# A change to a kernel

A Trainium2 kernel in raw Bass. Each change is traced through the code before it is run; then its result is given, and at the end why.

## The inputs

From the reference program:

~~~python
D_MODEL = 1024
BATCH = 1
SEQ = 512
DEPTH = 2
DEC_BATCH = 8
DEC_SEQ = 1
PAST_LEN = 1024
PAGE_SIZE = 128
N_EVEN = (DEPTH + 1) // 2
N_ODD = DEPTH // 2
A_WIDTH = D_MODEL // 2
DH_A = 128
H_A = A_WIDTH // DH_A
DK_B = 128
DV_B = 128
H_B = (D_MODEL // 2) // DK_B
PROJ_SPLITS = (A_WIDTH, 2 * A_WIDTH, 3 * A_WIDTH, 3 * A_WIDTH + H_B * DK_B,
               3 * A_WIDTH + 2 * H_B * DK_B, 3 * A_WIDTH + 2 * H_B * DK_B + H_B * DV_B)
N_PROJ = 3 * A_WIDTH + 2 * H_B * DK_B + 2 * H_B * DV_B
DILATED = ((128, 1), (512, 4), (2048, 16))
W_MAX = 2048
Q_BLOCK = 128
NUM_BUCKETS = 32
MAX_DISTANCE = 2048
HGRN_CHUNK = 64
POOL_WINDOWS = (2, 4, 8, 16)
POOL_GROUP = D_MODEL // 4
POOL_KEEP = 15
N_GROUPS = 4
EXPERTS_PER_GROUP = 8
N_EXPERTS = 32
TOP_K = 2
D_EXPERT = 512
MOE_BLOCK = 128
MOE_BLOCK_SMALL = 8
EPS = 1e-6
kernel_name = 'hybrid_dilated_hgrn2_pool_hmoe_step'
_drawn_inputs = setup_inputs
def setup_inputs(seed: int = 0) -> dict:
    key = jax.random.key(seed)
    ks = jax.random.split(key, 23)
    f32 = jnp.float32
    l_buf = min(W_MAX, PAST_LEN)
    def nrm(k, shape, scale):
        return jax.random.normal(k, shape, f32) * scale
    return {
        'x_prompt': nrm(ks[0], (BATCH, SEQ, D_MODEL), 1.0),
        'x_sample': nrm(ks[1], (DEC_BATCH, DEC_SEQ, D_MODEL), 1.0),
        'cache_win_k': nrm(ks[2], (N_EVEN, DEC_BATCH, l_buf, H_A, DH_A), 1.0),
        'cache_win_v': nrm(ks[3], (N_EVEN, DEC_BATCH, l_buf, H_A, DH_A), 1.0),
        'state_hgrn': nrm(ks[4], (N_EVEN, DEC_BATCH, H_B, DK_B, DV_B), 0.3),
        'state_pool': nrm(ks[5], (N_ODD, DEC_BATCH, POOL_KEEP, D_MODEL), 1.0),
        'rel_bias': nrm(ks[6], (NUM_BUCKETS, H_A), 0.5),
        'norm_mix': 1.0 + nrm(ks[7], (DEPTH, D_MODEL), 0.05),
        'norm_ffn': 1.0 + nrm(ks[8], (DEPTH, D_MODEL), 0.05),
        'norm_final': 1.0 + nrm(ks[9], (D_MODEL,), 0.05),
        'w_in': nrm(ks[10], (N_EVEN, D_MODEL, N_PROJ), D_MODEL ** -0.5),
        'w_out': nrm(ks[11], (N_EVEN, A_WIDTH + H_B * DV_B, D_MODEL), (A_WIDTH + H_B * DV_B) ** -0.5),
        'hgrn_lb': nrm(ks[12], (N_EVEN + 1, H_B * DK_B), 0.5),
        'hgrn_gnorm': 1.0 + nrm(ks[13], (N_EVEN, DV_B), 0.05),
        'pool_w': nrm(ks[14], (N_ODD, len(POOL_WINDOWS), POOL_GROUP, POOL_GROUP), POOL_GROUP ** -0.5),
        'pool_scale': 1.0 + nrm(ks[15], (N_ODD, D_MODEL), 0.05),
        'moe_wg_group': nrm(ks[16], (DEPTH, D_MODEL, N_GROUPS), D_MODEL ** -0.5),
        'moe_bg_group': nrm(ks[17], (DEPTH, N_GROUPS), 0.01),
        'moe_wg_exp': nrm(ks[18], (DEPTH, D_MODEL, N_EXPERTS), D_MODEL ** -0.5),
        'moe_bg_exp': nrm(ks[19], (DEPTH, N_EXPERTS), 0.01),
        'moe_w1': nrm(ks[20], (DEPTH, N_EXPERTS, D_MODEL, D_EXPERT), D_MODEL ** -0.5),
        'moe_w3': nrm(ks[21], (DEPTH, N_EXPERTS, D_MODEL, D_EXPERT), D_MODEL ** -0.5),
        'moe_w2': nrm(ks[22], (DEPTH, N_EXPERTS, D_EXPERT, D_MODEL), D_EXPERT ** -0.5),
    }
def setup_inputs(seed=0):
    import zlib
    import numpy as np
    out = dict(_drawn_inputs(seed))
    spreads = {}
    factors = {'moe_bg_group': 3.428, 'moe_bg_exp': 2.817}
    for name, (base, spread) in spreads.items():
        noise = np.random.default_rng([zlib.crc32(name.encode()), seed]).standard_normal(out[name].shape)
        drawn = base * np.exp(spread * noise) if base else spread * noise
        out[name] = __import__('jax').numpy.asarray(drawn.astype(out[name].dtype))
    for name, factor in factors.items():
        out[name] = (out[name] * factor).astype(out[name].dtype)
    return out
~~~

## The kernel

This version passes the check below. Parts that the changes do not touch are left out, as marked.

~~~python
from contextlib import ExitStack
import numpy as np
import concourse.bass as bass
from concourse import mybir
ALU = mybir.AluOpType
ACT = mybir.ActivationFunctionType
F32 = mybir.dt.float32
I32 = mybir.dt.int32
U32 = mybir.dt.uint32
AX = mybir.AxisListType
P = 128
D = 1024
KC = D // P
SEQ = 512
NT = SEQ // P
NB = 8
TILES = NT + 1
TOK = SEQ + NB
HEADS = 4
# ... lines 20 to 23 left out
NG = 4
EPG = 8
NE = 32
FE = 512
FC = FE // P
CAP = 64
NOV = 2 * TOK // (CAP + 1)
YROWS = TOK
NOWHERE = 4096
PAIRS = NE // 2
# ... lines 34 to 36 left out
PIECE = 4096
ZEROS = 4096
RING = 6
# ... lines 40 to 44 left out
KEEP = 15
# ... lines 46 to 50 left out
def shape_constants():
# ... lines 52 to 54 left out
    def columns(dist):
        dist = np.asarray(dist)
        ok = dist >= 0
        d = np.where(ok, dist, 0)
        mult = sum(((d % s == 0) & (d <= w) & ok).astype(np.int32) for w, s in BRANCHES)
        out = np.zeros((BUCKETS + 1, len(d)), np.float32)
        out[bucket(d), np.arange(len(d))] = mult > 0
        out[BUCKETS] = np.where(mult > 0, np.log(np.maximum(mult, 1)), NEG)
        return out
# ... lines 64 to 83 left out
    for g, w in enumerate(WINDOWS):
        own = ((s <= t) & (t - s < w)).astype(np.float32)
        before = (P + t - s < w).astype(np.float32)
# ... lines 87 to 97 left out
def build(nc, a, outs, consts):
# ... lines 99 to 105 left out
    with ExitStack() as ctx:
        ring = ctx.enter_context(nc.sbuf_tensor("ring", [P, RING, PIECE], F32))
        ARENA = 28600
        arena = ctx.enter_context(nc.sbuf_tensor("arena", [P, ARENA], F32))
        ps = ctx.enter_context(nc.psum_tensor("ps", [P, 8, 512], F32))
        def sem(name):
            return ctx.enter_context(nc.semaphore(name))
        def at(lo, *shape):
            n = int(np.prod(shape))
            assert lo + n <= ARENA, (lo, shape)
            v = arena[:, lo:lo + n]
            if len(shape) == 1:
                return v
            names = "abcd"[:len(shape)]
            return v.rearrange(f"p ({' '.join(names)}) -> p {' '.join(names)}",
                               **{k: s for k, s in zip(names, shape)})
# ... lines 122 to 162 left out
        kprod = [at(lo, AW) for lo in (13920, 14440)]
# ... lines 164 to 172 left out
        wl = [[ring[:, RB[i], 512 * j:512 * (j + 1)] for j in range(3)] for i in range(2)]
        q16 = [ring[:, RB[i], 1536:2048] for i in range(2)]
        k16 = [ring[:, RB[i], 2048:2560] for i in range(2)]
        qc = [ring[:, RB[i], 2560:3072] for i in range(2)]
        kdT = [ring[:, RB[i], 3072:3584] for i in range(2)]
        lexp = ring[:, RB[0], 3584:4096]
        smask = ring[:, RB[1], 3584:4096].rearrange("p (a b) -> p a b", a=4)
# ... lines 180 to 185 left out
        oyst = ring[:, 5, 0:D]
        OVER_SLOT = (2, 3, 4)
# ... lines 188 to 191 left out
        gat = [ring[:, t // 2, (t % 2) * 2 * D:(t % 2 + 1) * 2 * D].rearrange("p (k d) -> p k d", k=2) for t in range(NT)]
        gat.append(at(2048, 2, D))
        ogat = [ring[:, 2 + t // 2, (t % 2) * 2 * D:(t % 2 + 1) * 2 * D].rearrange("p (k d) -> p k d", k=2) for t in range(TILES)]
        htile = at(14400, KC, P)
        wr = at(15424, 2, KC, NG + NE)
        rbias = at(16000, 2, NG + NE)
        xgT = at(16072, KC, 2 * CAP)
        sg = at(17096, FE)
        hact = at(17608, FE)
        hactT = at(26900, FC, 2 * CAP)
        gain = [at(18120, D)]
        gain_of_router, gain_of_rows = [at(19144 + 2 * KC * i, 2, KC) for i in range(2)]
        R = 20168
        lg = at(R, TILES, NG + NE)
# ... lines 206 to 212 left out
        g4 = at(R + 425, TILES, NG)
# ... lines 214 to 216 left out
        sel = at(R + 485, TILES, NG, EPG)
# ... lines 218 to 233 left out
        ovf = at(R + 1701, NOV)
# ... lines 235 to 237 left out
        oblock = at(O + 640, TILES, 2, NOV)
        ogoes = at(O + 800, TILES, 2, NOV)
        oweighs = at(O + 960, TILES, 2, NOV)
        above = at(O + 1120, TILES, 2, NOV + 1)
# ... lines 242 to 245 left out
        oxslot = at(O + 1640, NOV).bitcast(U32)
        oyslot = at(O + 1656, NOV).bitcast(U32)
        ogslot = at(O + 1672, NOV)
        osecond = at(O + 1688, NOV)
        assert THR * NE <= 288 and NOV <= 24 and CAP > NOV and PAIRS == 16
        poolc = at(22216, 3, len(WINDOWS), P)
        poolstate = at(22216 + 1536, 2, len(WINDOWS), NB)
        prev = at(23816, D)
        mixT = at(24840, KC, P)
# ... lines 255 to 261 stand in the diff
        tri = at(C + 256, P)
        NSMALL = CAP + THR + TILES + NE + 2 * TILES
        small = at(C + 384, NSMALL)
        iota64 = small[:, 0:CAP]
# ... lines 266 to 274 left out
        tables = [at(lo, NOV + 1).bitcast(I32) for lo in (M + 20, M + 40)]
# ... lines 276 to 279 left out
        assert M + 80 < ARENA and NOV + 1 <= 20
# ... lines 281 to 338 left out
        state_stored = sem("state_stored")
# ... lines 340 to 358 left out
        wo_done = sem("wo_done")
# ... lines 360 to 391 left out
        over_gat = [sem(f"over_gat{l}") for l in range(2)]
        pool_in = sem("pool_in")
        mix_done = sem("mix_done")
# ... lines 395 to 401 stand in the diff
        xT_ready = sem("xT_ready")
        h_done = sem("h_done")
        silu_ready = sem("silu_ready")
# ... lines 405 to 407 left out
        y_done = sem("y_done")
# ... lines 409 to 412 left out
        over_step = [sem(f"over_step{l}") for l in range(2)]
# ... lines 414 to 420 left out
        QB, FB, IB, QA, KA, VA, GB = range(7)
        COLUMN = {QA: 0, KA: 1, VA: 2, QB: 3, FB: 4, IB: 5, GB: 6}
        SLOT_OF = {QB: 0, VA: 1, IB: 2, FB: 3, QA: 4, KA: 5, GB: 0}
        TURNED_PARTS = (QB, FB, QA, KA)
# ... lines 425 to 428 left out
        UNIT = {what: u for u, what in enumerate(PLAN)}
# ... lines 430 to 443 left out
        def step_at(s):
            first = 2 * UNIT[VA, 0] - 1
            dense = first + 2 * NT - 1
            if first <= s < dense and (s - first) % 2 == 0:
                return (s - first) // 2
# ... lines 449 to 460 left out
        def row_at(s):
            first = 2 * UNIT[GB, 3]
            return s - first if first <= s < first + TILES else None
        def stage_at(s):
            first = 2 * UNIT[QB, 0]
            return ((s - first) // 8, (s - first) % 8) if first <= s < first + 8 * HEADS else None
        def update_at(s):
            first = 2 * (SAMPLE0 + 2)
            return s - first if first <= s < first + NB else None
        QUERIES_AT = 2 * UNIT[KA, 0] + 1
# ... lines 471 to 478 stand in the diff
        stv = ring[:, STATE_SLOT, :].rearrange("p (b h v) -> p b h v", b=NB, h=HEADS)
        xp = a["x_prompt"].rearrange("b (t p) d -> p (b t) d", p=P)
        xs = a["x_sample"].rearrange("b t d -> (b t) d")
# ... lines 482 to 485 left out
        def pair_rows(name, layer, i):
            return a[name][layer, bass.ds(2 * i, 2), :, :].rearrange("a (p k) f -> p a (k f)", p=P)
# ... lines 488 to 496 left out
        def _(sp):
            def project_weights(c):
                col = COLUMN[c] * AW
                s = SLOT_OF[c]
                sp.dma_start(w1v[:, s], a["w_in"][0, :, col:col + AW].rearrange(
# ... lines 502 to 508 left out
            def spread_rows(b):
                sp.dma_start(ivb[b % 4], i_rows[b:b + 1, :].partition_broadcast(P).rearrange("p a d -> p (a d)")).then_inc(iv_in, 16)
            def cache(name, half, slot):
                for b in range(NB // 2):
                    src = a[name][0, half * NB // 2 + b].rearrange("r h d -> r (h d)")
                    dst = kvv[:, slot, b]
                    for to, of in ((dst[:, 0, :], src[PAST - P:PAST, :]),
                                   (dst[0:96, 1, :], src[512:893:4, :]),
                                   (dst[96:P, 1, :], src[0:497:16, :])):
                        sp.dma_start(to, of).then_inc(ring_in[slot], 16)
# ... lines 519 to 536 left out
            def output_weights(c):
                sp.dma_start(w1v[:, WOUT_SLOT + c], a["w_out"][0, :, c * 512:(c + 1) * 512].rearrange(
# ... lines 539 to 549 left out
            for l in range(2):
                sp.dma_start(wr[:, l, :, 0:NG], a["moe_wg_group"][l].rearrange("(k p) g -> p k g", p=P)).then_inc(router_in, 16)
                sp.dma_start(wr[:, l, :, NG:], a["moe_wg_exp"][l].rearrange("(k p) g -> p k g", p=P)).then_inc(router_in, 16)
                sp.dma_start(rbias[:, l, 0:NG], a["moe_bg_group"][l:l + 1, :].partition_broadcast(P).rearrange("p a d -> p (a d)")).then_inc(router_in, 16)
                sp.dma_start(rbias[:, l, NG:], a["moe_bg_exp"][l:l + 1, :].partition_broadcast(P).rearrange("p a d -> p (a d)")).then_inc(router_in, 16)
# ... lines 555 to 557 left out
            sp.wait_ge(att_out, NSTEP)
            with nc.allow_non_contiguous_dma(reason="2048 words of two norm weights, by column, once"):
                for l in range(2):
                    sp.dma_start(gain_of_router[:, l, :], a["norm_ffn"][l].rearrange("(k p) -> p k", p=P)).then_inc(router_in, 16)
# ... lines 562 to 573 stand in the diff
                for t in range(TILES):
                    n = rows_of(t)
                    src = y_rows[l].rearrange("(k r) d -> r k d", k=2)[t * P:t * P + n]
                    sp.dma_start(gat[t][0:n], src).then_inc(x_in[t], 16)
            for l in range(2):
                for j in ((0, 1, 2), (1, 2, 0))[l]:
# ... lines 580 to 582 left out
                        sp.wait_ge(router_in, 16 * 12)
                    if l == 0 and j == 1:
                        sp.wait_ge(o_done, NSTEP)
                    if l == 0 and j == 2:
# ... lines 587 to 596 stand in the diff
                with sp.If(n_over > 0):
                    sp.wait_ge(y_done, PAIRS * (l + 1))
                    with sp.Fori(0, NOV) as j:
                        with sp.If(n_over > j):
                            e = sp.value_load(tables[l][0:1, bass.ds(j, 1)], min_val=0, max_val=NE - 1)
                            for k, name in enumerate(("moe_w1", "moe_w3", "moe_w2")):
                                s = OVER_SLOT[k]
                                dst = w2v[:, s] if k == 2 else w1v[:, s]
                                sp.dma_start(dst, gate_rows(name, l, e)).then_inc(over_in[l], 16)
                            sp.wait_ge(over_step[l], over_count(j, ROWS))
# ... lines 607 to 619 left out
        def _(pool):
            pool.dma_start(masks, consts["c_masks"].rearrange("p (a b) -> p a b", a=4)).then_inc(masks_in, 16)
# ... lines 622 to 624 left out
            pool.dma_start(onehot[0:BUCKETS + 1], consts["c_onehot"]).then_inc(rel_in, 16)
# ... lines 626 to 631 left out
            def zeroed(rows, signal):
                pool.dma_start(rows.rearrange("(a r) d -> a (r d)", r=ZEROS // D), consts["c_zero"].broadcast_to([2 * YROWS * D // ZEROS, ZEROS])).then_inc(signal, 16)
# ... lines 634 to 639 left out
            for b in range(NB):
                if b >= 2:
                    pool.wait_ge(key_scored, 2 * (b - 1))
                pool.dma_start(qrep[b % 2], q_rows[b:b + 1, :].partition_broadcast(P).rearrange("p a d -> p (a d)")).then_inc(qrep_in[b % 2], 16)
            def gather(l, to, slots, signal):
                pool.indirect_dma_start(
                    out=to, out_offset=None, in_=hn_rows[l][:, :],
                    in_offset=bass.IndirectOffsetOnAxis(ap=slots, axis=0),
                    bounds_check=TOK - 1, oob_is_err=False).then_inc(signal, 16)
            def scatter(rows, of, slots, signal):
                pool.indirect_dma_start(
                    out=rows[:, :], out_offset=bass.IndirectOffsetOnAxis(ap=slots, axis=0),
                    in_=of, in_offset=None,
                    bounds_check=2 * YROWS - 1, oob_is_err=False).then_inc(signal, 16)
            for l in range(2):
                for p, t in enumerate(TILE_ORDER[l]):
# ... lines 656 to 666 left out
                for i in range(PAIRS):
                    if i + 2 < PAIRS:
                        pool.wait_ge(x_turned, PAIRS * l + i + 2)
                        gather(l, xg, xslot[:, i + 2:i + 3], xg_in)
# ... lines 671 to 676 stand in the diff
                with pool.If(n_over > 0):
                    zeroed(y_over[l], over_xin[l])
                    pool.wait_ge(over_xin[l], 16)
                    pool.wait_ge(x_turned, PAIRS * (l + 1))
                    pool.wait_ge(over_map[l], MAP_READY)
                    for j in range(NOV):
                        with pool.If(n_over > j):
                            gather(l, xg[0:CAP], oxslot[0:CAP, j:j + 1], over_xin[l])
                            pool.wait_ge(over_step[l], over_count(j, OUT))
# ... lines 686 to 695 left out
        def _(act):
            link = chained(act, act_chain)
            act.dma_start(gain0, a["norm_mix"][0:1, :].partition_broadcast(P).rearrange("p a d -> p (a d)")).then_inc(gain_in, 16)
            act.dma_start(at(C, 384), consts["c_square"]).then_inc(consts_in, 16)
            act.dma_start(small, consts["c_small"]).then_inc(consts_in, 16)
            def mean_root(i, t, x_, junk_):
                n = rows_of(t)
                r_ = rms[i % 2][0:n, t:t + 1]
                link(nc.scalar.activation(junk_[0:n], x_, ACT.Square, accum_out=r_))
                nc.scalar.activation(r_, r_, ACT.Sqrt, bias=eps[0:n], scale=1.0 / D).then_inc(root[i % 2], 1)
            PART = {QA: (qT, ACT.Copy), KA: (kT, ACT.Copy), QB: (qbT, ACT.Copy), FB: (fT, ACT.Sigmoid),
                    VA: (vtok, ACT.Copy), IB: (ib, ACT.Copy), GB: (gb, ACT.Copy)}
            def evacuate(unit, half=0):
                c, m = PLAN[unit]
                dst, fn = PART[c]
                piece = upto(unit - 1) + half
                act.wait_ge(piece_done, piece + 1)
                if c == QB:
                    if m >= 2:
                        act.wait_ge(q_ready, m - 1)
                    cols = slice(half * HALF, (half + 1) * HALF)
                    nc.scalar.activation(eq[m % 2][:, cols], ps[:, piece % 2, 0:HALF], ACT.Exp, scale=-1.0)
                    nc.scalar.activation(dst[:, m, cols], ps[:, piece % 2, 0:HALF], fn).then_inc(piece_out, 1)
                elif c in TURNED_PARTS:
                    if unit == UNIT[QA, 0]:
                        act.wait_ge(q_ready, HEADS)
                    nc.scalar.activation(dst[:, m, half * HALF:(half + 1) * HALF], ps[:, piece % 2, 0:HALF], fn).then_inc(piece_out, 1)
# ... lines 723 to 825 left out
            for u in range(UNITS + 1):
# ... lines 827 to 837 left out
                if 1 <= m <= NSTEP and m % NT == 0:
                    act.wait_ge(state_ready, m)
                    h = m // NT - 1
                    act.dma_start(s_prompt[0, 0, h], state[:, h, :]).then_inc(state_stored, 16)
# ... lines 842 to 889 left out
            def experts(l):
# ... lines 891 to 909 left out
                def mixed_columns(t, half):
                    act.wait_ge(mix_done, 2 * t + half + 1)
                    if t and half == 0:
                        act.wait_ge(pool_done, t)
                    nc.scalar.activation(mixT[:, 4 * half:4 * half + 4, 0:rows_of(t)],
                                         ps[:, half, :].rearrange("p (k c) -> p k c", k=4)[:, :, 0:rows_of(t)],
                                         ACT.Copy).then_inc(mixT_ready, 1)
                if l == 0:
                    late = TILE_ORDER[0].index(NT)
                    for u in range(TILES + 1):
# ... lines 920 to 922 left out
                        if u == late:
                            act.wait_ge(wo_done, 2 * u + 2)
# ... lines 925 to 931 left out
                else:
# ... lines 933 to 936 left out
                    for u in range(TILES + 2):
                        if u < TILES:
                            mixed_columns(u, 0)
                            mixed_columns(u, 1)
                            if u == NT - 1:
                                act.dma_start(p_prompt[0, 0], hall[P - KEEP:P, u, :]).then_inc(pooled_stored, 16)
                            if u == NT:
                                act.dma_start(p_sample[0].rearrange("b t d -> (b t) d"), hall[0:NB, u, :]).then_inc(pooled_stored, 16)
                                act.dma_start(gain[0], a["norm_final"].rearrange("(a d) -> a d", a=1).partition_broadcast(P).rearrange("p a d -> p (a d)")).then_inc(router_in, 16)
                        if u + 1 < TILES:
                            pool_root(u + 1)
                        if 0 <= u - 1 < TILES:
                            act.wait_ge(x_added, TILES + u)
                            mean_root(3, u - 1, x[0:rows_of(u - 1), u - 1, :], spare)
# ... lines 951 to 965 stand in the diff
                    act.wait_ge(h_done, PAIRS * l + i + 1)
                    nc.scalar.activation(sg, ps[:, 2, :], ACT.Silu).then_inc(silu_ready, 1)
                    act.wait_ge(y_done, PAIRS * l + i + 1)
                    if not first:
                        act.wait_ge(y_stored, 16 * (PAIRS - 1) * l + 16 * i)
                    scale = gslot[:, i:i + 1] if first else gslot[:, bass.ds(i, 1)]
                    nc.scalar.activation(yst, ps[:, 5:7, :].rearrange("p a b -> p (a b)"), ACT.Copy,
                                         scale=scale).then_inc(y_out, 1)
                act.wait_ge(gates_ready, l + 1)
                act.wait_ge(own_ready, l + 1)
                pair(0, True)
                with act.Fori(1, PAIRS) as i:
                    pair(i, False)
                act.wait_ge(tables_ready, l + 1)
                n_over = act.value_load(tables[l][0:1, NOV:NOV + 1], min_val=0, max_val=NOV)
                with act.If(n_over > 0):
                    act.wait_ge(over_map[l], MAP_READY)
                    with act.Fori(0, NOV) as j:
                        with act.If(n_over > j):
                            act.wait_ge(over_step[l], over_count(j, PRODUCTS))
                            nc.scalar.activation(sg[0:CAP], ps[0:CAP, 2, :], ACT.Silu).then_inc(over_step[l], 1)
                            act.wait_ge(over_step[l], over_count(j, ROWS))
                            nc.scalar.activation(oyst[0:CAP, :], ps[0:CAP, 5:7, :].rearrange("p a b -> p (a b)"),
                                                 ACT.Copy, scale=ogslot[0:CAP, bass.ds(j, 1)]).then_inc(over_step[l], 1)
# ... lines 990 to 1014 left out
            act.wait_ge(state_stored, 16 * HEADS)
            act.wait_ge(snew_stored, 16)
        @block.vector
        def _(dve):
            link = chained(dve, dve_chain)
            V = nc.vector
            def normed_rows(i, p, t, x_, gain_, to):
                n = rows_of(t)
                r_ = rms[i % 2][0:n, t:t + 1]
                dve.wait_ge(root[i % 2], TILES * (i // 2) + p + 1)
                link(V.reciprocal(r_, r_))
                return V.scalar_tensor_tensor(to, x_, r_, gain_[0:n], ALU.mult, ALU.mult)
# ... lines 1027 to 1266 left out
            def sample_attended():
                dve.wait_ge(sample_step, ATTENDED)
                for g in range(2):
                    r_ = slice(64 * g, 64 * g + 32)
                    V.tensor_copy(dheads[r_], ps[r_, 1, :]).then_inc(decode_step, 1)
# ... lines 1272 to 1296 left out
            def add_mix(l, p, t):
                n = rows_of(t)
                if l == 0:
                    dve.wait_ge(wo_done, WO_NEEDED[p])
# ... lines 1301 to 1305 left out
                else:
                    dve.wait_ge(pool_done, p + 1)
                    b = 4
                V.tensor_tensor(x[0:n, t, :], x[0:n, t, :], ps[0:n, b:b + 2, :].rearrange("p a b -> p (a b)"), ALU.add).then_inc(x_added, 1)
            def experts(l):
                link(V.memset(lg, 0.0))
                link(V.memset(g8, NEG))
                def roots_of_rows(p):
                    t = TILE_ORDER[l][p]
                    r_ = rms[1][0:rows_of(t), t:t + 1]
                    dve.wait_ge(root[1], TILES * l + p + 1)
                    V.reciprocal(r_, r_).then_inc(r_ready, 1)
                def route(p):
# ... lines 1319 to 1324 left out
                    V.scalar_tensor_tensor(lg[0:n, t, :], ps[0:n, 2, 0:NG + NE], rms[1][0:n, one], rbias[0:n, l, :], ALU.mult, ALU.add).then_inc(lg_ready, 1)
# ... lines 1326 to 1336 left out
                    V.tensor_tensor(dexp[:, t, 0:NG], lg[:, t, 0:NG], gm8[:, t, 0:1].broadcast_to([P, NG]), ALU.subtract)
                    V.tensor_tensor(dexp[:, t, NG:NG + 1], em8[:, t, 1:2], em8[:, t, 0:1], ALU.subtract)
# ... lines 1339 to 1360 left out
                if l == 0:
                    for u in range(TILES + 3):
# ... lines 1363 to 1365 left out
                        if u == 1:
                            sample_columns()
                            dve.wait_ge(router_in, 16 * 12)
                            V.tensor_tensor(wr.rearrange("p l k e -> p (l k) e"), wr.rearrange("p l k e -> p (l k) e"),
                                            wide(gain_of_router.rearrange("p l k -> p (l k)"), [P, 2 * KC, NG + NE], 2), ALU.mult).then_inc(wr_ready, 1)
# ... lines 1371 to 1378 left out
                else:
                    def pooled_rows(t):
                        if t == 0:
                            dve.wait_ge(pool_in, 16 * (4 + NG))
                        normed_rows(2, t, t, x[0:rows_of(t), t, :], gain[0], hall[0:rows_of(t), t, :]).then_inc(pooled_in, 1)
# ... lines 1384 to 1413 left out
                link(V.tensor_reduce(gden, dexp[:, :, 0:NG], AX.X, ALU.add))
                w_ = dexp[:, :, NG:NG + 1]
# ... lines 1416 to 1425 left out
                V.tensor_copy(tables[l][:, NOV:NOV + 1], ovend[:, NE - 1:NE])
                link(V.tensor_tensor(ecmp, wide(ovend, [P, NOV, NE], 1), wide(iota[:, 0:NOV], [P, NOV, NE], 2), ALU.is_le))
                link(V.tensor_reduce(ovf, ecmp, AX.X, ALU.add))
                link(V.tensor_scalar(ovf, ovf, float(NE - 1), None, ALU.min))
                V.tensor_copy(tables[l][:, 0:NOV], ovf).then_inc(tables_ready, 1)
                dve.wait_ge(gates_summed, l + 1)
                V.tensor_copy(gslot, ps[:, 7, 0:PAIRS]).then_inc(gates_ready, 1)
                def gated(i, first):
                    dve.wait_ge(silu_ready, PAIRS * l + i + 1)
                    if not first:
                        dve.wait_ge(hact_turned, PAIRS * l + i)
                    V.tensor_tensor(hact, sg, ps[:, 3, :], ALU.mult).then_inc(hact_ready, 1)
                    dve.wait_ge(hact_turned, PAIRS * l + i + 1)
                    if not first:
                        dve.wait_ge(y_done, PAIRS * l + i)
                    V.tensor_copy(hactT.rearrange("p k c -> p (k c)"), ps[:, 4, :]).then_inc(hactT_ready, 1)
                def columns(i, first):
                    dve.wait_ge(x_turned, PAIRS * l + i + 1)
                    if not first:
                        dve.wait_ge(h_done, PAIRS * l + i)
                    V.tensor_tensor(xgT, ps[:, 0:2, :].rearrange("p a (k c) -> p (a k) c", k=4),
                                    wide(gain_of_rows[:, l, :], [P, KC, 2 * CAP], 2), ALU.mult).then_inc(xT_ready, 1)
                columns(0, True)
# ... lines 1449 to 1452 left out
                link(last)
                V.tensor_tensor(own[0], own[0], own[1], ALU.add).then_inc(own_ready, 1)
                gated(0, True)
# ... lines 1456 to 1465 stand in the diff
                V.tensor_copy(memT[:, SEQ:TOK], ps[:, 7, 0:NB]).then_inc(memT_ready, 1)
                n_over = dve.value_load(tables[l][0:1, NOV:NOV + 1], min_val=0, max_val=NOV)
                gated(PAIRS - 1, False)
                with dve.If(n_over > 0):
# ... lines 1470 to 1478 left out
                    olink(V.tensor_tensor(above, wide(opart, [P, TILES, 2, NOV + 1], 3),
                                         iota64[:, 0:NOV + 1].unsqueeze(1).unsqueeze(1).broadcast_to([P, TILES, 2, NOV + 1]), ALU.is_ge))
                    olink(V.tensor_tensor(oblock, above[:, :, :, 0:NOV], above[:, :, :, 1:NOV + 1], ALU.subtract))
                    olink(V.tensor_reduce(opart, above[:, :, :, 1:NOV + 1], AX.X, ALU.add))
# ... lines 1483 to 1485 left out
                    olink(V.tensor_tensor(ogoes, oblock, wide(place_of, [P, TILES, 2, NOV], 3), ALU.mult))
                    V.tensor_tensor(oweighs, oblock, wide(gates, [P, TILES, 2, NOV], 3), ALU.mult).then_inc(over_map[l], 1)
                    dve.wait_ge(over_map[l], MAP_SUMMED)
                    osummed = ps[0:CAP, 7, 0:NOV]
                    V.tensor_copy(ogslot[0:CAP], ps[0:CAP, 7, NOV:2 * NOV])
# ... lines 1491 to 1495 left out
                    with dve.Fori(0, NOV) as j:
                        with dve.If(n_over > j):
                            dve.wait_ge(over_step[l], over_count(j, TURNED))
                            V.tensor_tensor(xgT[:, :, 0:CAP], ps[:, 0, :].rearrange("p (k c) -> p k c", k=KC),
                                            wide(gain_of_rows[:, l, :], [P, KC, CAP], 2), ALU.mult).then_inc(over_step[l], 1)
                            dve.wait_ge(over_step[l], over_count(j, SILU))
                            V.tensor_tensor(hact[0:CAP], sg[0:CAP], ps[0:CAP, 3, :], ALU.mult).then_inc(over_step[l], 1)
                            dve.wait_ge(over_step[l], over_count(j, ACT_TURNED))
                            V.tensor_copy(hactT[:, :, 0:CAP], ps[:, 4, 0:FC * CAP].rearrange("p (k c) -> p k c", k=FC)).then_inc(over_step[l], 1)
# ... lines 1505 to 1513 left out
            for u in range(TILES + 1):
# ... lines 1515 to 1519 left out
                if t >= 0:
                    if t == 0:
                        dve.wait_ge(router_in, 16 * 13)
                    normed_rows(4, t, t, x[0:rows_of(t), t, :], gain[0], x[0:rows_of(t), t, :]).then_inc(y_final, 1)
        @block.tensor
        def _(pe):
            T = nc.tensor
            pe.wait_ge(consts_in, 32)
            def turn_rows(t):
# ... lines 1529 to 1532 left out
                for k in range(KC):
# ... lines 1534 to 1536 left out
            def project(unit, part):
                c, m = PLAN[unit]
                slot = SLOT_OF[c]
                turned = c in TURNED_PARTS
                piece = upto(unit - 1) + (part if turned else 0)
                if part == 0:
                    pe.wait_ge(ring_in[slot], GB_IN if c == GB else 16)
                    if c == IB:
                        pe.wait_ge(hT_ready, m + 1)
                if piece >= 2 and (turned or part == 0):
                    pe.wait_ge(piece_out, piece - 1)
                for k in range(KC) if turned else range(part * KC // 2, (part + 1) * KC // 2):
                    if turned:
                        last = T.matmul(ps[:, piece % 2, 0:HALF], w1v[:, slot, k, m * P:(m + 1) * P], hT[:, k, part * HALF:(part + 1) * HALF],
                                        start=(k == 0), stop=(k == KC - 1))
                    elif m == NT:
                        r_ = slice(64 * (k % 2), 64 * (k % 2) + 32)
                        last = T.matmul(ps[r_, piece % 2, :], hT[:, k, TOK - 32:TOK], w1v[:, slot, k, :],
                                        start=(k < 2), stop=(k >= KC - 2))
                    else:
                        last = T.matmul(ps[:, piece % 2, :], hT[:, k, m * P:(m + 1) * P], w1v[:, slot, k, :],
                                        start=(k == 0), stop=(k == KC - 1))
                if turned or part == 1:
# ... lines 1560 to 1713 left out
            for u in range(UNITS):
# ... lines 1715 to 1721 left out
                elif u == NT:
                    pe.wait_ge(rel_ready, 2)
                    pe.wait_ge(hT_ready, TILES)
                    for j, (lo, hi) in enumerate(((0, 512), (512, ROWW))):
                        last = T.matmul(ps[0:HEADS, 4 + j, 0:hi - lo], relx[0:BUCKETS + 1, :], onehot[0:BUCKETS + 1, lo:hi], start=True, stop=True)
# ... lines 1727 to 1762 left out
            def project_out(p, c):
# ... lines 1764 to 1776 left out
                for k in range(KC):
                    if t < NT:
                        last = T.matmul(ps[:, b + c, :], catT[:, k, t * P:(t + 1) * P], w1v[:, WOUT_SLOT + c, k, :],
                                        start=(k == 0), stop=(k == KC - 1))
                    else:
                        r_ = slice(64 * (k % 2), 64 * (k % 2) + 32)
                        last = T.matmul(ps[r_, b + c, :], catT[:, k, TOK - 32:TOK], w1v[:, WOUT_SLOT + c, k, :],
                                        start=(k < 2), stop=(k >= KC - 2))
                last.then_inc(wo_done, 1)
            def pick_out():
# ... lines 1787 to 1789 left out
                last.then_inc(wo_done, 1)
# ... lines 1791 to 1800 left out
            def mix(t):
# ... lines 1802 to 1805 left out
                for k in range(KC):
# ... lines 1807 to 1813 left out
                    else:
                        T.matmul(out, prev[0:NB * KEEP, cols], poolstate[0:NB * KEEP, 0, g, :], start=True, stop=False)
# ... lines 1816 to 1818 left out
            def maps(t):
# ... lines 1820 to 1824 left out
                for g in range(NG):
                    if g % 2 == 0:
                        pe.wait_ge(mixT_ready, 2 * t + g // 2 + 1)
                    for k in range(2):
# ... lines 1829 to 1847 stand in the diff
                def turn_h(p):
                    t = TILE_ORDER[l][p]
                    n = rows_of(t)
# ... lines 1851 to 1858 left out
                    for k in range(KC):
# ... lines 1860 to 1862 left out
                def router_logits(p):
# ... lines 1864 to 1868 left out
                    for k in range(KC):
                        last = T.matmul(ps[0:n, 2, 0:NG + NE], htile[:, k, 0:n], wr[:, l, k, :], start=(k == 0), stop=(k == KC - 1))
                    last.then_inc(rlog_done, 1)
                def before(p):
                    return mem[:, TILE_ORDER[l][0], :] if p == 1 else over[:, p - 1, :]
                def ranks(p):
# ... lines 1875 to 1881 left out
                    if p:
                        last = T.matmul(out, ones, before(p), start=False, stop=True)
                    if p == TILES - 1:
                        last = T.matmul(ps[:, b, TILES * NE:(TILES + 1) * NE], ones, before(TILES), start=True, stop=True)
                    last.then_inc(rank_done, 1)
                def slot_sums(p):
                    t = TILE_ORDER[l][p]
                    pe.wait_ge(member_ready, TILES * l + p + 1)
                    for half in range(2):
                        for k in range(2):
                            last = T.matmul(ps[half * CAP:(half + 1) * CAP, 3, (TILES + 1) * NE + t * PAIRS:(TILES + 1) * NE + (t + 1) * PAIRS],
                                            member[:, t, k, :], goes[:, t, k, half:NE:2],
# ... lines 1894 to 1896 left out
                def gate_sums():
                    pe.wait_ge(weighs_ready, l + 1)
                    for half in range(2):
                        for t in range(TILES):
                            for k in range(2):
                                last = T.matmul(ps[half * CAP:(half + 1) * CAP, 7, 0:PAIRS], member[:, t, k, :], weighs[:, t, k, half:NE:2],
                                                start=(t == 0 and k == 0), stop=(t == TILES - 1 and k == 1))
                    last.then_inc(gates_summed, 1)
                def over_sums():
                    for c, of in enumerate((ogoes, oweighs)):
                        for t in range(TILES):
                            for k in range(2):
                                last = T.matmul(ps[0:CAP, 7, c * NOV:(c + 1) * NOV], omember[:, t, k, :], of[:, t, k, :],
# ... lines 1910 to 1956 left out
                def turn(i, first):
                    pe.wait_ge(xg_in, 16 * PAIRS * l + 16 * i + 16)
                    if not first:
                        pe.wait_ge(xT_ready, PAIRS * l + i)
# ... lines 1961 to 1973 stand in the diff
                    if not first:
                        pe.wait_ge(hactT_ready, PAIRS * l + i)
# ... lines 1976 to 1986 stand in the diff
                    if tiles[0] == NT:
                        pe.wait_ge(memT_ready, 2 * l + 1)
                    for t in tiles:
                        n = rows_of(t)
                        c = (t % NT) * P
                        last = T.transpose(ps[:, 7, c:c + n], own[0][0:n, t].rearrange("p a c -> p (a c)"), ident[0:n, 0:n])
                    last.then_inc(mem_turned, 1)
                def rows_of_last(t):
                    n = rows_of(t)
                    if t >= 3:
                        pe.wait_ge(moe_added, TILES * l + t - 2)
                    for c in range(2):
                        last = T.matmul(ps[0:n, LAST_BANK[t] + c, :], memT[:, t * P:t * P + n], yst[:, c * 512:(c + 1) * 512],
# ... lines 2000 to 2013 stand in the diff
                    pe.wait_ge(over_map[l], MAPPED)
                    over_sums()
                    with pe.Fori(0, NOV) as j:
                        with pe.If(n_over > j):
                            pe.wait_ge(over_in[l], 48 * j + 48)
                            pe.wait_ge(over_xin[l], 16 * j + 32)
                            pe.sem_inc(over_seen, 1)
                            for k in range(KC):
# ... lines 2022 to 2036 stand in the diff
                    pe.nop()
                with pe.Else():
                    pe.nop()
# ... lines 2040 to 2046 left out
_INS = ["x_prompt", "x_sample", "cache_win_k", "cache_win_v", "state_hgrn", "state_pool", "rel_bias", "norm_mix",
        "norm_ffn", "norm_final", "w_in", "w_out", "hgrn_lb", "hgrn_gnorm", "pool_w", "pool_scale", "moe_wg_group",
        "moe_bg_group", "moe_wg_exp", "moe_bg_exp", "moe_w1", "moe_w3", "moe_w2"]
_OUTS = [(1, SEQ, D), (NB, 1, D), (1, 1, SEQ, HEADS, DH), (1, 1, SEQ, HEADS, DH), (1, 1, HEADS, DH, DH), (1, 1, KEEP, D),
         (1, NB, 1, HEADS, DH), (1, NB, 1, HEADS, DH), (1, NB, HEADS, DH, DH), (1, NB, 1, D)]
def kernel(**inputs):
# ... lines 2053 to 2057 left out
    arrays, a, consts = {}, {}, {}
# ... lines 2059 to 2062 left out
    for name, v in shape_constants().items():
        arrays[name] = v
        consts[name] = nc.dram_tensor(name, v.shape, _mybir.dt.from_np(v.dtype), kind="ExternalInput").ap()
    outs = [nc.dram_tensor(f"out_{i}", s, _mybir.dt.float32, kind="ExternalOutput").ap() for i, s in enumerate(_OUTS)]
    build(nc, a, outs, consts)
    r = _run(nc, [arrays], core_ids=[0])
    return tuple(r.results[0][f"out_{i}"] for i in range(len(_OUTS)))
~~~

## The check

Each version is built for the chip and then run in the instruction-level simulator with its race detector on. The run must end, and the outputs must be finite and agree with the reference within bounds. A version can fail by a data race, a semaphore race, a deadlock, NaN or inf, wrong values, a read of memory that it has not written, or a refusal by the build. The simulator fills memory that was never written with NaN and refuses most reads of bytes that still belong to an earlier tile. The race detector takes semaphore waits and drains, with what follows from them, as order. Queue order serves between TensorE's matmuls and transposes, except in the row-tile case below; on another engine it does not order a compute instruction's write after an earlier compute instruction's read, whatever the distance. It also counts as data races, when nothing orders them, two engines on one PSUM bank and 32-partition quadrant, reads included; two matmuls from different row tiles of one tiling mode into one bank and quadrant; and two Pool instructions in which different Q7 cores both read or both write the same 16 partitions, the cores being counted from each operand's start partition. A wait on an engine's compute instruction covers its earlier compute instructions. Most reads of SBUF or PSUM bytes last written under another tensor's name are refused, padding included.

## Change 1, to the kernel above

~~~diff
--- before.py
+++ after.py
@@ -255,7 +255,9 @@
         pscale = at(25864, D)
         poolw = at(0, NG, 2, 256)
         spare = at(26900, D)
-        ecmp = at(2048, NOV, NE)
+        ecmp = at(26900, NOV, NE)
+        fourth = [at(lo, PIECE) for lo in (0, 22216)]
+        TURNS = 4
         C = 28000
         ident = at(C, P)
         ones = at(C + 128, P)
@@ -395,7 +397,7 @@
         mixT_ready = sem("mixT_ready")
         pool_done = sem("pool_done")
         y_final = sem("y_final")
-        wt_in = [sem(f"wt_in{j}") for j in range(3)]
+        wt_in = [sem(f"wt_in{j}") for j in range(4)]
         w1_used = sem("w1_used")
         xg_in = sem("xg_in")
         x_turned = sem("x_turned")
@@ -471,8 +473,16 @@
         DECODE0 = 2 * UNIT[GB, 0] + 2
         def upto(unit):
             return sum(2 if c in TURNED_PARTS else 1 for c, m in PLAN[:unit + 1])
-        def piece_slot(half, j):
-            return 2 * j + half
+        def slot_at(i, j):
+            return (3 * i + j) % 4 if i < TURNS else j
+        def weights(slot, half):
+            return fourth[half] if slot == 3 else ring[:, 2 * slot + half, :]
+        def landed(l, i, j, turned):
+            if turned and slot_at(i, j) == 3:
+                return 32 * (3 * l + (3 * i + j) // 4 + 1)
+            if turned:
+                return 16 * ((PAIRS - 1) * l + (3 * i + j) // 4 + 1)
+            return 16 * ((PAIRS - 1) * l + i)
         w1v = ring[:, :, :].rearrange("p s (k f) -> p s k f", k=KC)
         w2v = ring[:, :, :].rearrange("p s (k d) -> p s k d", k=FC)
         kvv = ring[:, :, :].rearrange("p s (b t c) -> p s b t c", b=NB // 2, t=2)
@@ -562,12 +572,15 @@
                     sp.dma_start(gain_of_rows[:, l, :], a["norm_ffn"][l].rearrange("(p k) -> p k", p=P)).then_inc(router_in, 16)
             sp.wait_ge(cat_ready, 2)
             sp.dma_start(x[0:NB, NT, :], x_rows(NT)).then_inc(xs_in, 16)
-            def load(l, i, j, before):
+            def load(l, i, j, slot, before):
                 if before is not None:
-                    sp.wait_ge((w1_used, h_done, y_done)[j], before)
-                s = piece_slot(0, j)
-                name = ("moe_w1", "moe_w3", "moe_w2")[j]
-                sp.dma_start(ring[:, s:s + 2, :], pair_rows(name, l, i)).then_inc(wt_in[j], 16)
+                    sp.wait_ge((w1_used, h_done, y_done)[before[0]], before[1])
+                rows = pair_rows(("moe_w1", "moe_w3", "moe_w2")[j], l, i)
+                if slot == 3:
+                    for half in range(2):
+                        sp.dma_start(fourth[half], rows[:, half, :]).then_inc(wt_in[slot], 16)
+                else:
+                    sp.dma_start(ring[:, 2 * slot:2 * slot + 2, :], rows).then_inc(wt_in[slot], 16)
             def load_results(l):
                 sp.wait_ge(w1_used, PAIRS * (l + 1))
                 sp.wait_ge(y_stored, 16 * (PAIRS - 1) * (l + 1))
@@ -587,10 +600,16 @@
                         sp.wait_ge(wo_done, 2 * TILES + 1)
                     if l == 1 and j == 0:
                         sp.wait_ge(gat_used, TILES)
-                    load(l, 0, j, None if l == 0 else PAIRS)
-                with sp.Fori(1, PAIRS) as i:
+                    load(l, 0, j, j, None if l == 0 else (j, PAIRS))
+                if l == 1:
+                    sp.wait_ge(pool_done, TILES)
+                load(l, 1, 0, 3, None)
+                for n in range(4, 3 * (TURNS + 1)):
+                    i, j = n // 3, n % 3
+                    load(l, i, j, slot_at(i, j), ((n - 4) % 3, PAIRS * l + (n - 4) // 3 + 1))
+                with sp.Fori(TURNS + 1, PAIRS) as i:
                     for j in range(3):
-                        load(l, i, j, PAIRS * l + i)
+                        load(l, i, j, j, (j, PAIRS * l + i))
                 load_results(l)
                 sp.wait_ge(tables_ready, l + 1)
                 n_over = sp.value_load(tables[l][0:1, NOV:NOV + 1], min_val=0, max_val=NOV)
@@ -671,6 +690,15 @@
                     if i + 1 < PAIRS:
                         pool.wait_ge(y_out, PAIRS * l + i + 1)
                         scatter(y_rows[l], yst, yslot[:, i:i + 1], y_stored)
+                    if l == 0 and i == TURNS - 1:
+                        pool.wait_ge(y_done, TURNS)
+                        pool.wait_ge(state_stored, 16 * HEADS)
+                        pool.dma_start(at(22216, 1536 + 64), consts["c_pool"]).then_inc(pool_in, 16)
+                        pool.dma_start(prev[0:NB * KEEP], a["state_pool"][0].rearrange("b r d -> (b r) d")).then_inc(pool_in, 16)
+                        pool.dma_start(pscale, a["pool_scale"].partition_broadcast(P).rearrange("p a d -> p (a d)")).then_inc(pool_in, 16)
+                        pool.dma_start(gain[0], a["norm_mix"][1:2, :].partition_broadcast(P).rearrange("p a d -> p (a d)")).then_inc(pool_in, 16)
+                        for g in range(NG):
+                            pool.dma_start(poolw[:, g], a["pool_w"][0, g].rearrange("(k p) c -> p k c", p=P)).then_inc(pool_in, 16)
                 pool.wait_ge(y_stored, 16 * (PAIRS - 1) * (l + 1))
                 pool.wait_ge(tables_ready, l + 1)
                 n_over = pool.value_load(tables[l][0:1, NOV:NOV + 1], min_val=0, max_val=NOV)
@@ -951,15 +979,6 @@
                             turned_rows(u - 1)
                         if 0 <= u - 2 < TILES:
                             scaled_rows(u - 2)
-                if l == 0:
-                    act.wait_ge(wo_done, 2 * TILES + 1)
-                    act.wait_ge(state_stored, 16 * HEADS)
-                    act.dma_start(at(22216, 1536 + 64), consts["c_pool"]).then_inc(pool_in, 16)
-                    act.dma_start(prev[0:NB * KEEP], a["state_pool"][0].rearrange("b r d -> (b r) d")).then_inc(pool_in, 16)
-                    act.dma_start(pscale, a["pool_scale"].partition_broadcast(P).rearrange("p a d -> p (a d)")).then_inc(pool_in, 16)
-                    act.dma_start(gain[0], a["norm_mix"][1:2, :].partition_broadcast(P).rearrange("p a d -> p (a d)")).then_inc(pool_in, 16)
-                    for g in range(NG):
-                        act.dma_start(poolw[:, g], a["pool_w"][0, g].rearrange("(k p) c -> p k c", p=P)).then_inc(pool_in, 16)
                 act.wait_ge(mem_ready, TILES * (l + 1))
                 nc.scalar.activation(dexp, dexp, ACT.Exp).then_inc(gexp_ready, 1)
                 def pair(i, first):
@@ -1456,10 +1475,13 @@
                 columns(1, False)
                 dve.wait_ge(mem_turned, 2 * l + 1)
                 V.tensor_copy(memT[:, 0:SEQ], ps[:, 7, :]).then_inc(memT_ready, 1)
+                with dve.Fori(1, PAIRS // 2) as i:
+                    gated(i, False)
+                    columns(i + 1, False)
                 if l == 0:
                     dve.wait_ge(pool_in, 16 * (4 + NG))
                     link(V.tensor_tensor(poolw, poolw, wide(pscale.rearrange("p (g c) -> p g c", g=NG), [P, NG, 2, 256], 2), ALU.mult))
-                with dve.Fori(1, PAIRS - 1) as i:
+                with dve.Fori(PAIRS // 2, PAIRS - 1) as i:
                     gated(i, False)
                     columns(i + 1, False)
                 dve.wait_ge(mem_turned, 2 * l + 2)
@@ -1829,19 +1851,21 @@
                         last = T.matmul(ps[0:n, 4 + g // 2, (g % 2) * 256:(g % 2 + 1) * 256], mixT[:, 2 * g + k, 0:n],
                                         poolw[:, g, k, :], start=(k == 0), stop=(k == 1))
                 last.then_inc(pool_done, 1)
-            def products(j, slots):
+            def products(j, pieces):
+                mats = [w.rearrange("p (k f) -> p k f", k=KC) for w in pieces]
                 for k in range(KC):
-                    for half, slot in enumerate(slots):
+                    for half, w in enumerate(mats):
                         r_ = slice(half * CAP, (half + 1) * CAP)
-                        last = T.matmul(ps[r_, 2 + j, :], xgT[:, k, r_], w1v[:, slot, k, :],
+                        last = T.matmul(ps[r_, 2 + j, :], xgT[:, k, r_], w[:, k, :],
                                         start=(k == 0), stop=(k == KC - 1))
                 return last
-            def results(halves):
+            def results(pieces):
+                mats = [w.rearrange("p (k d) -> p k d", k=FC) for w in pieces]
                 for c in range(2):
                     for k in range(FC):
-                        for half in halves:
+                        for half, w in enumerate(mats):
                             r_ = slice(half * CAP, (half + 1) * CAP)
-                            last = T.matmul(ps[r_, 5 + c, :], hactT[:, k, r_], w2v[:, piece_slot(half, 2), k, c * 512:(c + 1) * 512],
+                            last = T.matmul(ps[r_, 5 + c, :], hactT[:, k, r_], w[:, k, c * 512:(c + 1) * 512],
                                             start=(k == 0), stop=(k == FC - 1))
                 return last
             def experts(l):
@@ -1961,13 +1985,13 @@
                     for k in range(KC):
                         last = T.transpose(ps[:, k // 4, (k % 4) * P:(k % 4 + 1) * P], xg[:, k:D:KC], ident)
                     last.then_inc(x_turned, 1)
-                def pair(i, first, last):
+                def pair(i, first, last, slots, turned):
                     pe.wait_ge(xT_ready, PAIRS * l + i + 1)
                     if not first:
                         pe.wait_ge(hact_ready, PAIRS * l + i)
                     for j in range(2):
-                        pe.wait_ge(wt_in[j], 16 * PAIRS * l + 16 * i + 16)
-                        products(j, (piece_slot(0, j), piece_slot(1, j))).then_inc((w1_used, h_done)[j], 1)
+                        pe.wait_ge(wt_in[slots[j]], landed(l, i, j, turned))
+                        products(j, [weights(slots[j], half) for half in range(2)]).then_inc((w1_used, h_done)[j], 1)
                     if not last:
                         turn(i + 1, False)
                     pe.wait_ge(hact_ready, PAIRS * l + i + 1)
@@ -1976,11 +2000,11 @@
                     for k in range(FC):
                         t_ = T.transpose(ps[:, 4, k * P:(k + 1) * P], hact[:, k:FE:FC], ident)
                     t_.then_inc(hact_turned, 1)
-                    pe.wait_ge(wt_in[2], 16 * PAIRS * l + 16 * i + 16)
+                    pe.wait_ge(wt_in[slots[2]], landed(l, i, 2, turned))
                     pe.wait_ge(hactT_ready, PAIRS * l + i + 1)
                     if not first:
                         pe.wait_ge(y_out, PAIRS * l + i)
-                    results((0, 1)).then_inc(y_done, 1)
+                    results([weights(slots[2], half) for half in range(2)]).then_inc(y_done, 1)
                 def turn_members(tiles):
                     pe.wait_ge(own_ready, l + 1)
                     pe.wait_ge(gates_ready, l + 1)
@@ -2000,14 +2024,17 @@
                                         start=True, stop=True)
                     last.then_inc(last_done, 1)
                 turn(0, True)
-                pair(0, True, False)
-                turn_members(range(NT))
-                with pe.Fori(1, PAIRS - 1) as i:
-                    pair(i, False, False)
+                base = (0, 1, 2)
+                for i in range(TURNS):
+                    pair(i, i == 0, False, [slot_at(i, j) for j in range(3)], True)
+                    if i == 0:
+                        turn_members(range(NT))
+                with pe.Fori(TURNS, PAIRS - 1) as i:
+                    pair(i, False, False, base, False)
                 turn_members((NT,))
                 pe.wait_ge(tables_ready, l + 1)
                 n_over = pe.value_load(tables[l][0:1, NOV:NOV + 1], min_val=0, max_val=NOV)
-                pair(PAIRS - 1, False, True)
+                pair(PAIRS - 1, False, True, base, False)
                 with pe.If(n_over > 0):
                     pe.wait_ge(y_out, PAIRS * (l + 1))
                     pe.wait_ge(memT_ready, 2 * l + 2)
@@ -2022,15 +2049,15 @@
                                 last = T.transpose(ps[:, 0, k * CAP:(k + 1) * CAP], xg[0:CAP, k:D:KC], ident[0:CAP, 0:CAP])
                             last.then_inc(over_step[l], 1)
                             pe.wait_ge(over_step[l], over_count(j, COLUMNS))
-                            products(0, OVER_SLOT[0:1])
-                            products(1, OVER_SLOT[1:2]).then_inc(over_step[l], 1)
+                            products(0, [ring[:, OVER_SLOT[0], :]])
+                            products(1, [ring[:, OVER_SLOT[1], :]]).then_inc(over_step[l], 1)
                             pe.wait_ge(over_step[l], over_count(j, GATED))
                             pe.sem_inc(over_seen, 1)
                             for k in range(FC):
                                 last = T.transpose(ps[:, 4, k * CAP:(k + 1) * CAP], hact[0:CAP, k:FE:FC], ident[0:CAP, 0:CAP])
                             last.then_inc(over_step[l], 1)
                             pe.wait_ge(over_step[l], over_count(j, ACT_COLUMNS))
-                            results((0,)).then_inc(over_step[l], 1)
+                            results([ring[:, OVER_SLOT[2], :]]).then_inc(over_step[l], 1)
                             pe.wait_ge(over_step[l], over_count(j, OUT))
                         with pe.Else():
                             pe.nop()
~~~

### Trace

1. The diff, hunk by hunk.
- `ecmp` moves from arena word 2048 to 26900. New `fourth` views sit at words 0..4095 and 22216..26311. `TURNS = 4`.
- `wt_in` grows to four semaphores.
- `piece_slot` is replaced by `slot_at`, `weights` and `landed`.
- SP `load` takes a slot and a (semaphore, count) pair. Slot 3 is two DMAs into `fourth`.
- SP unrolls loads n = 3..14, with `pool_done` awaited for l = 1. Its `Fori` starts at 5.
- The pooling loads (`poolc`, `prev`, `pscale`, `gain[0]`, `poolw`, semaphore `pool_in`) move from ACT to POOL at i = 3.
- The ACT block goes, with its waits on `wo_done` and `state_stored`.
- The DVE loop is split at 8, and the `poolw` scaling sits between the halves.
- PE `products` and `results` take views. `pair` waits on `landed`. Pairs 0..3 are unrolled. Overflow calls use `ring[:, OVER_SLOT[k], :]`.

2. Slots. With n = 3i + j the slot is n % 4 for i < 4: pair 0 uses 0,1,2; pair 1 uses 3,0,1; pair 2 uses 2,3,0; pair 3 uses 1,2,3; pair 4 onwards uses 0,1,2. Load n waits on semaphore `(n - 4) % 3` at count `(n - 4) // 3 + 1`, the consumer of piece n - 4.
- n = 4 (slot 0) waits `w1_used >= 1`, the reader of slot 0 in pair 0.
- n = 7 (slot 3) waits `w1_used >= 2`, the reader of slot 3 in pair 1.
- n = 11 (slot 3) waits `h_done >= 3`; pair 2, j = 1 read slot 3.
- n = 12, 13, 14 go to slots 0, 1, 2, which equal n % 4, and wait `y_done >= 3`, `w1_used >= 4`, `h_done >= 4`: pieces 8, 9, 10, the last readers of those slots.
- From i = 5, `(j, PAIRS * l + i)` names pair i - 1 in the same slot.
Every refill follows the previous reader of its slot.

3. Counts on `wt_in`. Slot 0 receives n = 0, 4, 8, 12 and i = 5..15, so 15 loads per layer; slots 1 and 2 likewise. That matches `(PAIRS - 1) * l`. Turned: n = 8 gives 16 × 3 = 48, the third load. Unturned: pair 4 waits 16 × 4 = 64, the fourth load; pair 15 waits 240. Layer 1, pair 0 waits 256. Slot 3 gets 3 loads of 32 per layer: waits 32, 64, 96, then 128. Can a wait be met by the wrong increments? The two DMAs of slot 3 are awaited only at their full sum, and the next load on any slot is issued after a PE increment that follows the wait. The counts are unambiguous.

4. Deadlock from the moved pooling loads? POOL at i = 3 has waited `y_out >= 4` and then `y_done >= 4`; neither needs `pool_in`. The gather for pair 5 was issued earlier in that trip, and the eight DMAs wait only on `state_stored`. DVE waits `pool_in >= 128` after `gated(7)` and `columns(8)`; 4 + NG = 8 DMAs give 128. No cycle forms. The loads overwrite `fourth` after `y_done >= 4`, which follows piece 11, the last reader in layer 0.

5. The removed waits. `state_stored` is kept on POOL. `wo_done >= 11` follows from `y_done >= 4`: SP's j = 2 load waited for it and PE waited for that load. `gain[0]`, `prev` and `pscale` are therefore written later than before, and the reads of them come behind a wait on `pool_in`.

6. First load into `fourth`, layer 0: `load(l, 1, 0, 3, None)` has no wait of its own. SP has by then waited `router_in`, `o_done >= NSTEP`, `cat_ready >= 2`, `att_out` and `wo_done >= 2 * TILES + 1`. What lived in words 0..4095 and 22216..26311? The old code wrote words 0..2047, 22216..24839 and 25864..26887 under two waits, `wo_done` and `state_stored >= 16 * HEADS`. That second wait guards `act.dma_start(s_prompt[0, 0, h], state[:, h, :])`, an ACT-queue DMA that reads `state`. SP shows no wait on `state_stored` before its write. A compute wait on ACT does not stand in for it: the Trainium skill, "DMA: Bandwidth & Descriptors", says only the full completion increment shows that a DMA is finished. The placement of `state` is left out. The wait could equally guard `gain[0]` at 18120 or `pscale` past 26311, both outside `fourth`. The printed lines do not settle whether `state` lies under `fourth`; the question stays open.

7. The remaining words of `fourth` in layer 0. Words 2048..4095 held `ecmp`, now moved, and hold `gat[NT]`, which `load_results` writes after `w1_used >= 16`, well after pair 3. `mixT` at 24840..25863 is used only in layer 1. Attention-phase views over these words are in omitted lines; their PE readers precede `wo_done`, which SP awaits.

8. First load into `fourth`, layer 1. Readers of `poolw` and `mixT` are the `maps` matmuls, ended by `pool_done`; readers of `poolc`, `poolstate` and `prev` are the `mix` matmuls, earlier in PE order. `sp.wait_ge(pool_done, TILES)` covers both. `pscale` and the `poolw` scaling on DVE precede `pooled_rows`, which feeds `mix`. `gat[NT]` of layer 0 is covered by `sp.wait_ge(gat_used, TILES)` at j = 0. The layer 0 results have been consumed by then.

9. The `poolw` scaling between the DVE loops. It follows `columns(8)` and writes words nobody else reads in that window; `link` chains it. The loops cover i = 1..7 and 8..14, then `gated(15)`, the same set as before.

10. `ecmp` at 26900, NOV = 1040 // 65 = 16, so 512 words, overlapping `spare` and `hactT`. Does its write race ACT's Square into `spare`? ACT's last `mean_root` of the layer increments `root`, which DVE awaits in `roots_of_rows` before routing, so those writes are ordered first. Against PE's reads of `hactT` in layer 0: layer 1's DVE code follows the layer 0 final additions and `pool_done`, which PE raises after all `results`. Against the following `hactT` copy: the reduce over `ecmp` is `link`ed, and `gated(0)` waits `hact_turned`, downstream of later DVE work. All are views of one tensor, `arena`, so no name conflict arises.

11. PE views. `fourth[half]` is [128, 4096], giving k = 8 × 512 or 4 × 1024, as `w1v` and `w2v`. `rows[:, half, :]` is [128, 4096], contiguous. In the overflow path the old `results((0,))` used slot 2·2 + 0 = 4, equal to `OVER_SLOT[2]`. No space is added.

12. Weighing. Slots, counts and layer 1 hazards close on printed lines, and no fault is certain. The riskiest new access is the SP write into `fourth` in layer 0: `sp.wait_ge(wo_done, 2 * TILES + 1)` closes it against attention-phase readers, but not visibly against the `state` store of step 6. If `state` lies under `fourth`, a data race would come first. A pass is the slightly likelier forecast, with that race as the main alternative.

Verdict before the run: it passes the check (chance of passing: 55 in 100).

### Result

The version passed the check. It also gave the right result on a Trainium2 chip.

## Why change 1 passed

A near version failed with a semaphore race:

~~~text
SemaphoreRace: PE (I-5134) waits for semaphore $228 wt_in0 >= 16, which can be met by SP (I-165) (incremented it to 16) and also by SP (I-171) (incremented it to 48): on hardware the wait may pass after either.
~~~

From that version to this one (the hunks that bear on the fault; one other is left out):

~~~diff
--- before.py
+++ after.py
@@ -398,5 +398,5 @@
         pool_done = sem("pool_done")
         y_final = sem("y_final")
-        wt_in = [sem(f"wt_in{j}") for j in range(3)]
+        wt_in = [sem(f"wt_in{j}") for j in range(4)]
         w1_used = sem("w1_used")
         xg_in = sem("xg_in")
@@ -478,6 +478,10 @@
         def weights(slot, half):
             return fourth[half] if slot == 3 else ring[:, 2 * slot + half, :]
-        def landed(l, i, j, more):
-            return 16 * ((PAIRS + 1) * l + i + 1 + more)
+        def landed(l, i, j, turned):
+            if turned and slot_at(i, j) == 3:
+                return 32 * (3 * l + (3 * i + j) // 4 + 1)
+            if turned:
+                return 16 * ((PAIRS - 1) * l + (3 * i + j) // 4 + 1)
+            return 16 * ((PAIRS - 1) * l + i)
         w1v = ring[:, :, :].rearrange("p s (k f) -> p s k f", k=KC)
         w2v = ring[:, :, :].rearrange("p s (k d) -> p s k d", k=FC)
@@ -575,7 +579,7 @@
                 if slot == 3:
                     for half in range(2):
-                        sp.dma_start(fourth[half], rows[:, half, :]).then_inc(wt_in[j], 16)
+                        sp.dma_start(fourth[half], rows[:, half, :]).then_inc(wt_in[slot], 16)
                 else:
-                    sp.dma_start(ring[:, 2 * slot:2 * slot + 2, :], rows).then_inc(wt_in[j], 16)
+                    sp.dma_start(ring[:, 2 * slot:2 * slot + 2, :], rows).then_inc(wt_in[slot], 16)
             def load_results(l):
                 sp.wait_ge(w1_used, PAIRS * (l + 1))
@@ -1982,10 +1986,10 @@
                         last = T.transpose(ps[:, k // 4, (k % 4) * P:(k % 4 + 1) * P], xg[:, k:D:KC], ident)
                     last.then_inc(x_turned, 1)
-                def pair(i, first, last, slots, more):
+                def pair(i, first, last, slots, turned):
                     pe.wait_ge(xT_ready, PAIRS * l + i + 1)
                     if not first:
                         pe.wait_ge(hact_ready, PAIRS * l + i)
                     for j in range(2):
-                        pe.wait_ge(wt_in[j], landed(l, i, j, more[j]))
+                        pe.wait_ge(wt_in[slots[j]], landed(l, i, j, turned))
                         products(j, [weights(slots[j], half) for half in range(2)]).then_inc((w1_used, h_done)[j], 1)
                     if not last:
@@ -1997,5 +2001,5 @@
                         t_ = T.transpose(ps[:, 4, k * P:(k + 1) * P], hact[:, k:FE:FC], ident)
                     t_.then_inc(hact_turned, 1)
-                    pe.wait_ge(wt_in[2], landed(l, i, 2, more[2]))
+                    pe.wait_ge(wt_in[slots[2]], landed(l, i, 2, turned))
                     pe.wait_ge(hactT_ready, PAIRS * l + i + 1)
                     if not first:
~~~

The fragile place is `load(l, 1, 0, 3, None)`. It is the look-ahead load into `fourth`, issued with no wait on PE's use of this layer's pair 0 weights, while pair 0's first load may still be in flight.

It holds because completion is counted per slot: `then_inc(wt_in[slot], 16)` and `pe.wait_ge(wt_in[slots[j]], landed(l, i, j, turned))`. Slot 3 has its own semaphore, awaited only at full sums (32, 64, 96, then 128). Each refill of a slot waits on a PE increment raised after PE's wait for the previous load, so each semaphore has one load in flight.

The near version counted per matrix, on `wt_in[j]`. Pair 0's `moe_w1` load took `wt_in0` to 16, and the two `fourth` DMAs added 32, giving 48. That matches the message: PE's wait for 16 can be met by I-165 or by I-171, the latter likely the second `fourth` DMA.

The rule comes from the message and from the Trainium skill, "DMA: Bandwidth & Descriptors": two DMAs in flight on one semaphore can fill a count before the first has landed, and the skill asks for one semaphore per in-flight slot. The passing kernel before the change shared `wt_in[j]` safely, since each refill first waited on `w1_used`, `h_done` or `y_done`. The near version on a chip: not run.

The trace in hindsight. Step 3 decided it: "the next load on any slot is issued after a PE increment that follows the wait", with 15 loads per ring slot and 3 of 32 for slot 3 per layer. Step 2 supplied the refill waits.

Step 6 left open whether `state` lies under `fourth`. The race detector reported no race there, but the run does not show whether the words are disjoint or ordered by omitted lines. Step 5 (PE's wait before reading `prev`), step 6 (the condition on the `router_in` wait) and step 7 (attention-phase views) rested on left-out lines.

To carry over. When a change adds a look-ahead DMA into an extra buffer, list every DMA that increments each awaited semaphore. Check that each later increment that the wait does not count is ordered after that wait, or after the increments that it counts; the Trainium skill asks for one semaphore per in-flight slot.
